# A change to a kernel

A Trainium2 kernel in raw Bass. Each change is traced through the code before it is run; then its result is given, and at the end why.

## The inputs

From the reference program:

~~~python
D_MODEL = 1024
BATCH = 1
SEQ = 256
DEPTH = 1
MEM_LEN = 256
EPS = 1e-6
S5_WIDTH = 512
S5_GROUP = 16
S5_GROUPS = S5_WIDTH // S5_GROUP
S5_STATE = 64
SGU_WIDTH = 1024
SGU_HEADS = 8
SGU_HEAD_DIM = SGU_WIDTH // SGU_HEADS
CHUNK = 128
XATTN_HEADS = 4
XATTN_HEAD_DIM = D_MODEL // XATTN_HEADS
D_FF = ((8 * D_MODEL // 3 + 255) // 256) * 256
OFF_U = S5_WIDTH
OFF_V = OFF_U + SGU_WIDTH
OFF_GA = OFF_V + SGU_WIDTH
OFF_GB = OFF_GA + D_MODEL
IN_COLS = OFF_GB + D_MODEL
DEPTH_2 = 2
GRID_W = 64
CTX_LEN = 256
HEAD_DIM = 64
BRANCH_WIDTH = D_MODEL // 2
FOURIER_GROUP_DIM = 64
FOURIER_GROUPS = BRANCH_WIDTH // FOURIER_GROUP_DIM
CONV_WIDTH = BRANCH_WIDTH
CONV_KERNEL = 31
GQA_Q_HEADS = BRANCH_WIDTH // HEAD_DIM
GQA_GROUP = 4
GQA_KV_HEADS = GQA_Q_HEADS // GQA_GROUP
DIFF_QK_DIM = HEAD_DIM
DIFF_V_DIM = 2 * HEAD_DIM
DIFF_HEADS = BRANCH_WIDTH // DIFF_V_DIM
N_BRANCH = 4
FFN_HIDDEN = -(-8 * D_MODEL // (3 * 256)) * 256
ROPE_BASE = 10000.0
Q_BLOCK = 128
LN_EPS = 1e-5
def setup_inputs(seed=0):
    out = dict(first_inputs(seed))
    for name, value in second_inputs(seed + 1).items():
        if name != "x":
            out[name + "_2"] = value
    return out
def setup_inputs(seed=0):
    import zlib
    import numpy as np
    out = dict(_drawn_inputs(seed))
    spreads = {}
    factors = {'mix_norm_g': 4.762,
     's5_lam_re': 8.0,
     's5_lam_im': 3.506,
     's5_log_step': 3.547,
     's5_b_re': 4.925,
     's5_b_im': 4.935,
     's5_c_re': 4.946,
     's5_c_im': 4.872,
     'sgu_ln_g': 8.0,
     'sgu_ln_b': 8.0,
     'sgu_bias': 7.574,
     'xattn_norm_g': 8.0,
     'mem_norm_g': 8.0,
     'ffn_norm_g': 3.892,
     'norm_mix_2': 8.0,
     'conv_b_2': 8.0,
     'conv_ln_g_2': 8.0,
     'conv_ln_b_2': 8.0,
     'q_norm_2': 8.0,
     'k_norm_2': 8.0,
     'lam_q1_2': 4.222,
     'lam_k1_2': 3.076,
     'lam_q2_2': 3.802,
     'lam_k2_2': 5.47,
     'diff_norm_2': 8.0,
     'norm_ffn_2': 6.851,
     'final_norm_2': 2.904}
    for name, (base, spread) in spreads.items():
        noise = np.random.default_rng([zlib.crc32(name.encode()), seed]).standard_normal(out[name].shape)
        drawn = base * np.exp(spread * noise) if base else spread * noise
        out[name] = __import__('jax').numpy.asarray(drawn.astype(out[name].dtype))
    for name, factor in factors.items():
        out[name] = (out[name] * factor).astype(out[name].dtype)
    return out
~~~

## The kernel

This version passes the check below. Parts that the changes do not touch are left out, as marked.

~~~python
from contextlib import ExitStack
import concourse.bass as bass
from concourse import mybir
import numpy as np
F32 = mybir.dt.float32
F32R = mybir.dt.float32r
ALU = mybir.AluOpType
ACT = mybir.ActivationFunctionType
AX = mybir.AxisListType
P = 128
T = 256
D = 1024
DC = D // P
HALF = 512
HC = HALF // P
# ... lines 16 to 34 left out
COLS = {}
def _place_columns():
    at = 0
    for name, rows in (("mix_norm_g", 8), ("mem_norm_g", 8), ("xattn_norm_g", 8), ("ffn_norm_g", 8),
                       ("final_norm_g", 8), ("norm_mix_2", 16), ("norm_ffn_2", 16), ("final_norm_2", 8),
                       ("c_2", 8), ("c_ctx_2", 8), ("s5_d", 4), ("conv_b_2", 8), ("conv_ln_g_2", 8),
                       ("conv_ln_b_2", 8)):
        COLS[name] = at
        at += rows
    return at
NVEC = _place_columns()
FFN_BEHIND = {"c0": ("", "c0"), "x1": ("x1",)}
def schedule():
# ... lines 48 to 51 left out
    for p in ("c0", "x0", "c1", "x1"):
        if p == "c1":
            s += [(p + "kv", 1), (p + "dk", 2)] + feed_forward("x0") + [(p + "dv", 2)]
        else:
            s += [(p + k, n) for k, n in (
                ("conv_u", 2), ("conv_g", 2), ("four", 2), ("q", 2), ("kv", 1), ("dq", 2), ("dk", 2), ("dv", 2),
                ("gate0", 4), ("proj0", 2), ("gate1", 4), ("proj1", 2), ("gate3", 4), ("proj3", 2),
# ... lines 59 to 61 left out
    return s
ROW_KIND = ("proj_a", "ffn_down")
BANKS = {"proj0": ((0, 1), (2, 3)), "gate1": ((0,), (1,), (2,), (0,)), "proj1": ((1, 2), (0, 1)),
# ... lines 65 to 70 stand in the diff
def _number_units():
    at, uses = 0, [0] * 4
    for name, n in schedule():
        FIRST[name], COUNT[name], BANK_USES[name] = at, n, list(uses)
        at += n
        if name[2:] in BANKS:
            for k, banks in enumerate(BANKS[name[2:]]):
                UNIT_USES[name, k] = [(b, uses[b]) for b in banks]
                uses = [x + (b in banks) for b, x in enumerate(uses)]
# ... lines 80 to 83 left out
        else:
            uses = [x + (n - b + 3) // 4 for b, x in enumerate(uses)]
# ... lines 86 to 88 left out
def early_order():
# ... lines 90 to 92 left out
    for b, n in enumerate((4, 3, 3, 4, 3, 3, 4, 4)):
# ... lines 94 to 99 left out
EARLY_AT = {x: i for i, x in enumerate(EARLY)}
DENSE_AT = {x: i for i, x in enumerate([x for x in EARLY if x[0] != "ada"])}
# ... lines 102 to 119 left out
def build(nc, t, out, consts):
    ctx = ExitStack()
    with ctx:
        def sb(name, shape, dt=F32):
            return ctx.enter_context(nc.sbuf_tensor(name, shape, dt))
        def sem(name):
            return ctx.enter_context(nc.semaphore(name))
# ... lines 127 to 167 left out
        cols = sb("cols", [P, NVEC])
# ... lines 169 to 178 left out
        rstd = sb("rstd", [P, T])
        m = sb("m", [P, DC, T])
        gate = sb("gate", [P, DC, T])
# ... lines 182 to 188 left out
        with over:
            b_high = over.enter_context(nc.sbuf_tensor("b_high", [P, HC, T], F32R))
            again = ExitStack()
            with again:
                b_sq = again.enter_context(nc.sbuf_tensor("b_sq", [P, HC, T], F32))
            b_rest = over.enter_context(nc.sbuf_tensor("b_rest", [P, HC, T], F32R))
            again = ExitStack()
            with again:
                work = again.enter_context(nc.sbuf_tensor("work", [P, 9216], F32))
            work_r = over.enter_context(nc.sbuf_tensor("work_r", [P, 9216], F32R))
# ... lines 199 to 206 left out
        acc = work[:, 2176:3200].rearrange("p (c t) -> p c t", c=HC)
# ... lines 208 to 216 left out
        out_high, out_rest = (work_r[:, i:i + 2048].rearrange("p (c t) -> p c t", c=DC) for i in (0, 2048))
# ... lines 218 to 240 left out
        def kind_of(key):
            return key if key == "mem" else key[2:]
# ... lines 243 to 271 left out
        L = ctx.enter_context(nc.psum_tensor("L", [P, 4, 512], F32))
# ... lines 273 to 276 left out
        landed = [sem(f"landed{i}") for i in range(RAW)]
        high_ready, rest_ready, unit_done = sem("high_ready"), sem("rest_ready"), sem("unit_done")
        early_done, early_out = sem("early_done"), sem("early_out")
        ident_in, x_in, mem_in, ctx_in, masks_in, rows_in, braw_in, craw_in = [
            sem(x) for x in ("ident_in", "x_in", "mem_in", "ctx_in", "masks_in", "rows_in", "braw_in", "craw_in")]
        params_turned, params_out, tokens_turned, blocks_turned, blocks_out, mod_turned, sgu_turned, sgu_w_out = [
            sem(x) for x in ("params_turned", "params_out", "tokens_turned", "blocks_turned", "blocks_out", "mod_turned",
                             "sgu_turned", "sgu_w_out")]
        s5_pow, n_again_high, n_again = sem("s5_pow"), sem("n_again_high"), sem("n_again")
        x_out, s5_cblk, s5_add, ln_centred = sem("x_out"), sem("s5_cblk"), sem("s5_add"), sem("ln_centred")
        mid_in = [sem(f"mid_in{i}") for i in range(2)]
        fill_in = [sem(f"fill_in{i}") for i in range(2)]
        mid_done, fill_done, late_rows_in = sem("mid_done"), sem("fill_done"), sem("late_rows_in")
        bank_free = [sem(f"bank_free{i}") for i in range(4)]
        consts_in, params_in = sem("consts_in"), sem("params_in")
        sgu_in, dft_in, lam_in = sem("sgu_in"), sem("dft_in"), sem("lam_in")
        flats_set, dve_step, act_step, pool_step = sem("flats_set"), sem("dve_step"), sem("act_step"), sem("pool_step")
        turned, turned_out = sem("turned"), sem("turned_out")
        sq_ready, sum_ready, ms_ready, root_ready, scaled, n_high_ready, n_ready = [
            sem(x) for x in ("sq_ready", "sum_ready", "ms_ready", "root_ready", "scaled", "n_high_ready", "n_ready")]
        ada_row, ada_rows_in, mod_ready = sem("ada_row"), sem("ada_rows_in"), sem("mod_ready")
        silu_ready = sem("silu_ready")
        s5_act_in, s5_act, s5_coef_rows, s5_coef, s5_blk, s5_tab = [
            sem(x) for x in ("s5_act_in", "s5_act", "s5_coef_rows", "s5_coef", "s5_blk", "s5_tab")]
        s5_bt, s5_bu, s5_rot, s5_scan, s5_w, s5_y, s5_yout, xa_ready = [
            sem(x) for x in ("s5_bt", "s5_bu", "s5_rot", "s5_scan", "s5_w", "s5_y", "s5_yout", "xa_ready")]
        gelu_y, branch_ready, glu_sig, merged = [
            sem(x) for x in ("gelu_y", "branch_ready", "glu_sig", "merged")]
        ln_sum, ln_sq, ln_root, ln_ready, sgu_mm, sgu_out, m_split = [
            sem(x) for x in ("ln_sum", "ln_sq", "ln_root", "ln_ready", "sgu_mm", "sgu_out", "m_split")]
        h_ready, q_ready, k_ready, v_ready, scores, neg_max, expd, probs, probs_T, probs_T_high, attended, o_ready = [
            sem(x) for x in ("h_ready", "q_ready", "k_ready", "v_ready", "scores", "neg_max", "expd", "probs",
                             "probs_T", "probs_T_high", "attended", "o_ready")]
        probs_T_rest, op_high, op_rest = sem("probs_T_rest"), sem("op_high"), sem("op_rest")
        up_act, hid_ready = sem("up_act"), sem("hid_ready")
        z_ready, four1, four1c, four2 = sem("z_ready"), sem("four1"), sem("four1c"), sem("four2")
        conv_a, conv_sig, conv_step, conv_st, conv_stc, conv_root, conv_n = [
            sem(x) for x in ("conv_a", "conv_sig", "conv_step", "conv_st", "conv_stc", "conv_root", "conv_n")]
# ... lines 315 to 321 stand in the diff
        lam_dot, lam_exp = sem("lam_dot"), sem("lam_exp")
        stored, spilled, restored = sem("stored"), sem("spilled"), sem("restored")
        block = ctx.enter_context(nc.Block())
        def col(name, c, n=1):
            return cols[:, COLS[name] + c:COLS[name] + c + n]
# ... lines 327 to 352 left out
        def ahead_high(act, u, last):
# ... lines 354 to 389 left out
        def evacuated(eng, name):
            for b in range(4):
                eng.wait_ge(bank_free[b], after(name, b))
# ... lines 393 to 404 left out
        def ended_at(key, i):
            return [(name, k) for name, k, q in quarters_at(key, i) if q == 3]
        TASKS = {}
# ... lines 408 to 491 left out
        def _(sp):
# ... lines 493 to 547 left out
            def load(u, src, dst=None):
# ... lines 549 to 553 left out
                sp.dma_start(raw[:, slot, :] if dst is None else dst, src).then_inc(landed[slot], 16)
# ... lines 555 to 621 left out
        def _(pool):
            n = [0]
            def link(ins):
                n[0] += 1
                ins.then_inc(pool_step, 1)
                pool.wait_ge(pool_step, n[0])
# ... lines 628 to 651 left out
            def make_table(b):
# ... lines 653 to 670 left out
                pool.sem_inc(s5_tab, 1)
# ... lines 672 to 684 left out
            def other_halves(i, dst, x):
                for b in range(4):
                    pool.dma_start(dst[32 * b:32 * (b + 1)], x[32 * (b ^ 1):32 * (b ^ 1) + 32]).then_inc(half_in[i], 16)
# ... lines 688 to 698 left out
            def doubled_keys(p):
                pool.wait_ge(qk_n, NUM_OF[p] + 1)
                if p in ROPE_OF:
                    pool.wait_ge(d_rot, 4 * ROPE_OF[p] + 4)
                at = T * PASSES[NUM_OF[p]][2]
# ... lines 704 to 709 stand in the diff
                        rotation_operands(key[:2], ROPE_OF[key[:2]])
                    doubled_keys(key[:2])
                for at in range(-1, len(TASKS[key])):
                    for what, h, _, done in SPLITS[key, at]:
                        src = operand(key, what, h)
# ... lines 715 to 720 stand in the diff
                    pool.wait_ge(ada_row, 6)
                    rows_to_columns(pool, 5, late_rows_in)
# ... lines 723 to 727 left out
        def _(pe):
            mm = nc.tensor.matmul
            def begin(u, banks):
                pe.wait_ge(rest_ready, u.count(1))
                for b, n in banks:
                    if not isinstance(n, int) or n > 0:
                        pe.wait_ge(bank_free[b], n)
# ... lines 735 to 737 left out
            def product(dst, wh, wr, xh, xr, first, last, skip=False, weights_move=False):
                ops = ((wh, xh), (wh, xr), (wr, xh)) if not weights_move else ((wh, xh), (wr, xh), (wh, xr))
                for i, (w, x) in enumerate(ops):
                    a, b = (x, w) if weights_move else (w, x)
                    ins = mm(dst, a, b, start=first and i == 0, stop=last and i == 2, skip_group_check=skip)
# ... lines 743 to 823 left out
            def acc_linear(name, xh, xr, before={}):
# ... lines 825 to 828 left out
                def other_banks():
                    for b in range(2, 4):
                        pe.wait_ge(bank_free[b], BANK_USES[name][b])
# ... lines 832 to 862 left out
            def attention(key, before, parts_of, values_of, beside={}, clear={}, between=None, ahead=None):
# ... lines 864 to 945 left out
            def early_cols(x, acts, chunk=None):
                w, bank = early_begin(x)
# ... lines 948 to 958 left out
            def early_rows(x, acts):
                w, bank = early_begin(x)
# ... lines 961 to 1036 left out
            pe.wait_ge(params_in, 16 * (len(COLS) + 1 + 4 + 2 * LAYERS))
            nc.tensor.transpose(L[:, 0, 0:NVEC], par[0:NVEC, 0:P], ident[0:NVEC, 0:NVEC])
# ... lines 1039 to 1051 left out
            ins.then_inc(s5_bt, 1)
            pe.wait_ge(s5_coef, 1)
            token_sums(1, 3)
# ... lines 1055 to 1061 stand in the diff
            pe.wait_ge(s5_blk, 6)
            for q in range(4):
                pe.wait_ge(blocks_out, q + 1)
# ... lines 1065 to 1117 left out
            def turn_modulation(l, bank):
# ... lines 1119 to 1121 left out
                nc.tensor.transpose(M[:, bank, 0:96], ada_rows[0:96, l, :], ident[0:96, 0:96]).then_inc(mod_turned, 1)
# ... lines 1123 to 1146 left out
            cols_linear("mem_o", before={2: lambda: pe.wait_ge(ada_row, ADA_GROUPS)}, chunk=split_chunk(2), xh=out_high, xr=out_rest)
# ... lines 1148 to 1159 left out
            for num, (p, l, s) in enumerate(PASSES):
# ... lines 1161 to 1181 left out
                def q_sums():
# ... lines 1183 to 1188 left out
                    ins.then_inc(qn_sum, 1)
                def turn_v():
                    evacuated(pe, p + "kv")
                    if full:
                        pe.wait_ge(qn_root, nf + 1)
# ... lines 1194 to 1226 left out
                def head_read(k):
                    pe.wait_ge(o_ready, NHEADS[p + "diff"] - DIFF_HEADS + k)
# ... lines 1229 to 1240 left out
                attention(p + "diff", p + "proj0", lambda h, mp, qt: head_parts(HEAD * mp, qt),
                          lambda h, bank: [(bank[:, 0:T], slice(0, P))],
                          {0: lambda: conv_sums(1, acc), 6: lambda: conv_sums(2, b_sq), 14: lambda: head_sums(0)},
                          {0: lambda: pe.wait_ge(conv_n, 3 * nf + 1), 1: lambda: pe.wait_ge(conv_n, 3 * nf + 2),
# ... lines 1245 to 1263 left out
        def _(act):
            A = nc.scalar.activation
            def linear(name, one, beside={}, start=0, until={}):
                def step(u, j, k):
# ... lines 1268 to 1270 left out
                    if one is not None:
                        act.wait_ge(unit_done, u.count(1))
                        ins = one(j, k, u)
                        if ins is not None:
                            ins.then_inc(bank_free[k % 4], 1)
# ... lines 1276 to 1278 left out
            def out_to(name, dst, func=ACT.Copy, scale=1.0, beside={}, start=0):
                linear(name, lambda j, k, u: A(dst[:, 2 * j:2 * j + 2, :].rearrange("p a t -> p (a t)"), L[:, k % 4, :], func,
                                               scale=scale), beside, start)
# ... lines 1282 to 1284 left out
            def squares_of(k, h, b0=0, b1=4):
# ... lines 1286 to 1289 left out
                for b in range(b0, b1):
                    if k in BEFORE_NORM:
                        act.wait_ge(bank_free[b], after(BEFORE_NORM[k], b))
                    A(m[:, 2 * b:2 * b + 2, :], h[:, 2 * b:2 * b + 2, :], ACT.Square).then_inc(sq_ready, 1)
            def root_of(k):
                if k < 2:
                    act.wait_ge(ms_ready, k + 1)
                    A(rstd[:, :], rstd[:, :], ACT.Sqrt).then_inc(root_ready, 1)
                else:
                    act.wait_ge(sum_ready, k + 1)
                    act.wait_ge(scaled, SCALED[k])
                    A(rstd[:, :], M[:, 0, 0:T], ACT.Sqrt, scale=1.0 / D, bias=flat[:, 2:3]).then_inc(root_ready, 1)
            def highs_of(k, shift, c0=0, c1=DC):
                if k not in (2, 4):
                    act.wait_ge(mod_ready, 2 if k in (8, 10, 11, 12) else 1)
                for c in range(c0, c1):
                    act.wait_ge(scaled, SCALED[k] + c + 1)
                    A(n_high[:, c, :], m[:, c, :], ACT.Identity, bias=shift(c)).then_inc(n_high_ready, 1)
# ... lines 1308 to 1314 left out
            def split_high_of(src, sem_, base, scale=1.0, b0=0, b1=4, dst=n_high):
                for b in range(b0, b1):
                    act.wait_ge(sem_, base + b + 1)
                    A(dst[:, 2 * b:2 * b + 2, :], src[:, 2 * b:2 * b + 2, :], ACT.Copy, scale=scale).then_inc(n_high_ready, 1)
            def gate_out(name, k):
                nf, at = FULL_OF[name[:2]], BRANCHES.index(name[-1])
                act.wait_ge(merged, 8 + 16 * nf + (4 * (at - 1) + k + 1 if at else 0))
                act.wait_ge(unit_done, FIRST[name] + k + 1)
                bank = BANKS[name[2:]][k][0] if at else k
                A(gate[:, 2 * k:2 * k + 2, :].rearrange("p a t -> p (a t)"), L[:, bank, :], ACT.Tanh,
                  scale=0.5).then_inc(bank_free[bank], 1)
            def unit_ended(name, k, more=True):
                if name[2:6] == "gate":
# ... lines 1328 to 1330 left out
            def attention(key, beside={}, ahead=None):
                nk = keys_of(key)[1]
                exps, (th, tr) = store_of(key)
                tasks = TASKS[key]
                def split(at, only=None):
                    for what, h, x, _ in SPLITS[key, at]:
                        if only is not None and h != only:
                            continue
# ... lines 1339 to 1344 left out
                def exponentials(i, x):
# ... lines 1346 to 1348 left out
                    if kind_of(key) == "gqa":
                        at, scale = 1, q_scale[:, x["qt"], x["h"]:x["h"] + 1]
                    else:
                        at, scale = 0, 1.0
                    A(exps[i % 3][:, 0:nk], score_bank[x["g"] % 2][:, 0:nk], ACT.Exp, bias=soft[:, x["g"] % 4, at:at + 1],
                      scale=scale, accum_out=soft[:, x["g"] % 4, 2:3]).then_inc(expd, 1)
# ... lines 1355 to 1397 left out
            for name in COLS:
# ... lines 1399 to 1409 left out
            A(rows[:, 9, :], rows[:, 7, :], ACT.Sin, scale=0.5).then_inc(s5_act, 1)
            A(rows[:, 10, :], rows[:, 3, :], ACT.Tanh, scale=0.5).then_inc(s5_act, 1)
# ... lines 1412 to 1416 left out
                A(m[:, 2 * b:2 * b + 2, :].rearrange("p a t -> p (a t)"), M[:, b, :], ACT.Square).then_inc(sq_ready, 1)
            act.wait_ge(craw_in, 16 * 2)
            act.wait_ge(masks_in, 16)
# ... lines 1420 to 1426 stand in the diff
            def ada_out(grp, src):
                if grp:
                    act.wait_ge(ada_rows_in, 16 * 8 * min(grp, 3))
# ... lines 1430 to 1435 left out
                act.sem_inc(ada_row, 1)
            def early(x):
# ... lines 1438 to 1445 left out
                bank = L[:, DENSE_AT[x] % 2, :]
                if name == "zv":
                    A(zv[:, 0, k * T:(k + 1) * T], bank[:, 0:T], ACT.Gelu_apprx_tanh, accum_out=soft[:, 0, k:k + 1])
                    A(zv[:, 1, k * T:(k + 1) * T], bank[:, T:2 * T], ACT.Gelu_apprx_tanh, accum_out=soft[:, 1, k:k + 1]).then_inc(early_out, 1)
                    return
                if name == "mem_v":
                    dst, src = mem_v[:, :, k * T:(k + 1) * T], bank.rearrange("p (a n) -> p a n", a=2)
                else:
                    to = {"xa": xaT, "zu": zu, "mem_k": mem_kT}[name]
                    dst, src = to[:, 2 * k:2 * k + 2, :].rearrange("p a t -> p (a t)"), bank
                A(dst, src, ACT.Gelu_apprx_tanh if name == "zu" else ACT.Copy).then_inc(early_out, 1)
# ... lines 1457 to 1467 left out
            def layer_norm_sums():
                act.wait_ge(ln_sum, 1)
                for a in range(2):
                    A(zv[:, a, :], zv[:, a, :], ACT.Identity, bias=stats[:, a, 1:2]).then_inc(ln_centred, 1)
# ... lines 1472 to 1509 left out
            def glu_out(j, k, u):
                for b in range(2):
                    A(ln_square[:, 512 * b:512 * (b + 1)], L[:, b, :], ACT.Sigmoid).then_inc(bank_free[b], 1)
# ... lines 1513 to 1517 left out
            act.wait_ge(merged, 4)
# ... lines 1519 to 1528 left out
            def mem_q_out(split, first):
                def rounded(j):
                    act.wait_ge(bank_free[j], after("mem_q", j))
# ... lines 1532 to 1549 left out
            def feed_forward(pre):
# ... lines 1551 to 1553 left out
                def one(j, k2, u):
# ... lines 1555 to 1563 left out
                    A(gate[:, 4 * buf:4 * buf + 2, :].rearrange("p a t -> p (a t)"), L[:, k2 % 4, :], ACT.Silu).then_inc(up_act, 1)
# ... lines 1565 to 1573 left out
                with act.Fori(0, n // 4 - 1) as i:
                    for k2 in range(4):
                        ahead_high(act, Unit(first + 4 + k2, i), UNITS)
                        if k2 % 2 == 0:
                            act.wait_ge(unit_done, Unit(first + 4 + k2, i).count(1))
                            act.wait_ge(hid_ready, base + 2 * i + 2 + k2 // 2 - 1)
                            A(gate[:, 2 * k2:2 * k2 + 2, :].rearrange("p a t -> p (a t)"), L[:, k2, :],
                              ACT.Silu).then_inc(up_act, 1)
# ... lines 1582 to 1594 left out
            for num, (p, l, s) in enumerate(PASSES):
# ... lines 1596 to 1602 left out
                def q_roots():
                    act.wait_ge(qn_sum, nf + 1)
                    A(q_scale[:, :, :].rearrange("p a h -> p (a h)"), M[:, 3, 0:16], ACT.Sqrt, scale=1.0 / HEAD, bias=flat[:, 2:3]).then_inc(qn_root, 1)
# ... lines 1606 to 1663 left out
                if not full:
                    continue
                def conv_squares():
                    act.wait_ge(conv_n, 3 * nf + 1)
                    multiplied(act, p + "proj0")
                    A(b_sq[:, :, :], acc, ACT.Square).then_inc(conv_st, 1)
                def conv_sqrt():
                    act.wait_ge(conv_n, 3 * nf + 2)
                    A(rstd[:, :], rstd[:, :], ACT.Sqrt).then_inc(conv_root, 1)
                def conv_silu():
# ... lines 1674 to 1681 stand in the diff
                    act.wait_ge(branch_ready, 2 + 4 * nf + 2)
                    A(acc[:, c, :], oT[:, c, :], ACT.Square).then_inc(on_sq, 1)
                def head_roots():
                    act.wait_ge(on_ms, 2 * nf + 2)
                    A(dq, dq, ACT.Sqrt).then_inc(on_root, 1)
                def heads_high():
                    act.wait_ge(q_ready, nf + 1)
                    multiplied(act, p + "proj1")
                    A(b_high[:, :, :], oT, ACT.Copy).then_inc(z_ready, 1)
                act.wait_ge(merged, 8 + 16 * nf)
                out_to(p + "gate0", gate, ACT.Tanh, scale=0.5)
                linear(p + "proj0", None)
                act.wait_ge(v_ready, num + 1)
                if rx is not None:
# ... lines 1696 to 1702 stand in the diff
                act.wait_ge(o_ready, NHEADS[p + "gqa"])
                multiplied(act, p + "proj3")
                A(b_high[:, :, :], og, ACT.Copy).then_inc(z_ready, 1)
                unit_ended(p + "gate2", 2)
                unit_ended(p + "gate2", 3)
                unit_ended(p + "proj2", 0)
                unit_ended(p + "proj2", 1, more=False)
                split_high_of(m, merged, 8 + 16 * nf + 12, 0.5, dst=out_high)
                if p in OUT_NORM:
                    def squares_behind_merge(k):
                        act.wait_ge(m_split, 4 * (3 + nf) + 4)
                        squares_of(k, hx if p == "c0" else hc)
                    k = OUT_NORM[p]
# ... lines 1716 to 1722 left out
            for b in range(4):
                half, a = b // 2, b % 2
                act.wait_ge(turned_out, b + 1)
                act.dma_start(out[0, a * P:(a + 1) * P, half * HALF:(half + 1) * HALF],
                              gate[:, 2 * b:2 * b + 2, :].rearrange("p a t -> p (a t)")).then_inc(stored, 16)
            act.wait_ge(stored, 16 * 4)
        @block.vector
        def _(dve):
            V = nc.vector
            n = [0]
            def link(ins):
                n[0] += 1
                ins.then_inc(dve_step, 1)
                dve.wait_ge(dve_step, n[0])
# ... lines 1737 to 1763 left out
            def norm(k, h, gain, shift, split=True, dst=None):
                inverse_root(k)
                if not split:
                    scale_chunks(h, gain, dst=dst)
# ... lines 1768 to 1775 left out
            def turn_out(h, base):
# ... lines 1777 to 1782 left out
                dve.sem_inc(h_ready, 1)
            def n_split(src, count, scale=None, b0=0, b1=4, to_high=n_high, to_rest=n_rest):
                for b in range(b0, b1):
                    dve.wait_ge(n_high_ready, count + b + 1)
                    rest, x, high = to_rest[:, 2 * b:2 * b + 2, :], src[:, 2 * b:2 * b + 2, :], to_high[:, 2 * b:2 * b + 2, :].bitcast(F32)
                    if scale is None:
# ... lines 1789 to 1795 stand in the diff
                for x, (bank, used) in enumerate(UNIT_USES[name, k]):
                    b = 2 * k + x
                    g, mm_ = (y[:, 2 * b:2 * b + 2, :].rearrange("p a t -> p (a t)") for y in (gate, m))
                    if at:
                        (gate_bank, gate_used), = UNIT_USES[owner, b]
                    else:
# ... lines 1802 to 1807 stand in the diff
                    else:
# ... lines 1809 to 1815 stand in the diff
                def one(j, k, u):
                    for o in range(2):
                        ins = V.scalar_tensor_tensor(h[:, 2 * j + o, :], L[:, k % 4, o * T:(o + 1) * T], gain(2 * j + o),
                                                     h[:, 2 * j + o, :], ALU.mult, ALU.add)
                    ins.then_inc(bank_free[k % 4], 1)
                linear(name, one, beside, until=until)
                evacuated(dve, name)
                dve.sem_inc(h_ready, 1)
            def merge_rows(name, first, beside={}):
# ... lines 1825 to 1828 left out
                for b in range(5):
                    if b < 4:
                        V.tensor_tensor(pair(m if first else gate, b), pair(gate, b), L[:, b, :], ALU.mult).then_inc(bank_free[b], 1)
                    if b:
                        dve.wait_ge(bank_free[b - 1], after(name, b - 1))
                        if first:
                            dve.sem_inc(merged, 1)
                        else:
                            V.tensor_tensor(pair(m, b - 1), pair(m, b - 1), pair(gate, b - 1), ALU.add).then_inc(merged, 1)
            def attention(key, out_of, negl=None, beside={}, ahead=None):
                nk = keys_of(key)[1]
                exps, (th, tr) = store_of(key)
                tasks = TASKS[key]
                def negative_max(x):
                    dve.wait_ge(scores, x["g"] + 1)
                    top = V.tensor_reduce(soft[:, x["g"] % 4, 0:1], score_bank[x["g"] % 2][:, 0:nk], AX.X, ALU.max, negate=True)
                    if kind_of(key) == "gqa":
# ... lines 1846 to 1935 left out
            def token_mean(k, bank):
                dve.wait_ge(sum_ready, k + 1)
                V.tensor_scalar(rstd[:, :], L[:, bank, 0:T], 1.0 / D, EPS, ALU.mult, ALU.add).then_inc(ms_ready, 1)
# ... lines 1939 to 1946 left out
            link(V.tensor_tensor(R(10), R(6), R(1), ALU.mult))
            link(V.tensor_tensor(R(9), R(9), R(10), ALU.add))
# ... lines 1949 to 1961 stand in the diff
            def power(lv):
                return doubled[:, :, lv % 4, lv // 4, :]
# ... lines 1964 to 1976 left out
            for k in range(4):
                w = 1 << k
                pc, ps = (doubled[:, i, k].rearrange("p h n -> p (h n)").unsqueeze(1).unsqueeze(3).to_broadcast((P, 2, 2 * TILES, w)) for i in range(2))
# ... lines 1980 to 1987 left out
            up = lambda x: x.unsqueeze(3).to_broadcast((P, 4, 16, 16))
            low = lambda x: x.unsqueeze(2).to_broadcast((P, 4, 16, 16))
# ... lines 1990 to 1998 left out
            dve.sem_inc(s5_pow, 1)
# ... lines 2000 to 2091 left out
            def modulation_out(l, bank):
# ... lines 2093 to 2099 left out
                dve.sem_inc(mod_ready, 1)
            dve.sem_inc(h_ready, 1)
            dve.sem_inc(h_ready, 1)
            linear("gate_b", beside={2: lambda: n_split(zu, NHIGH_EVENTS["yb"], to_high=yb_high, to_rest=yb_rest)})
            def proj_b_out(j, k, u):
                g, mm_ = (x[:, 2 * j:2 * j + 2, :].rearrange("p a t -> p (a t)") for x in (gate, m))
                if j == 0:
                    evacuated(dve, "gate_b")
                V.tensor_tensor(g, g, L[:, k, :], ALU.mult).then_inc(bank_free[k], 1)
                dve.wait_ge(bank_free[k], after("proj_b", k))
                V.tensor_tensor(mm_, mm_, g, ALU.add).then_inc(merged, 1)
# ... lines 2111 to 2148 left out
            def feed_forward(pre):
# ... lines 2150 to 2160 left out
                def pair(i, k2, gates, done):
# ... lines 2162 to 2171 left out
                    dve.sem_inc(bank_free[k2 - 1], 1)
                    dve.sem_inc(bank_free[k2], 1)
# ... lines 2174 to 2200 left out
                else:
# ... lines 2202 to 2206 left out
                    def last_chunks():
                        scale_chunks(hx, last_gain, 3, DC, hx)
                        dve.wait_ge(scaled, SCALED[6] + DC)
                        dve.sem_inc(h_ready, 1)
# ... lines 2211 to 2218 left out
                for b in range(4):
# ... lines 2220 to 2222 left out
                    ins.then_inc(bank_free[b], 1)
                evacuated(dve, name)
                dve.sem_inc(h_ready, 1)
            for num, (p, l, s) in enumerate(PASSES):
# ... lines 2227 to 2241 left out
                def q_scales():
                    dve.wait_ge(qn_root, nf + 1)
# ... lines 2244 to 2261 left out
                def taps_done():
                    dve.wait_ge(conv_step, CONV_STEPS * (nf + 1))
                    dve.sem_inc(conv_st, 1)
# ... lines 2265 to 2267 left out
                def bc(i, w):
                    return rope[:, i, :].unsqueeze(1).to_broadcast((P, w, T))
# ... lines 2270 to 2273 left out
                def rotate(i, x, other, dst):
# ... lines 2275 to 2278 left out
                    V.tensor_tensor(dst, x, other, ALU.add).then_inc(d_rot, 1)
# ... lines 2280 to 2287 left out
                def conv_centre():
                    dve.wait_ge(conv_stc, 2 * nf + 1)
                    link(V.tensor_scalar(rstd[:, :], M[:, 3, T:2 * T], -1.0 / HALF, None, ALU.mult))
                    link(V.tensor_tensor(acc, acc, rstd[:, :].unsqueeze(1).to_broadcast((P, HC, T)), ALU.add))
                    dve.sem_inc(conv_n, 1)
                def conv_mean_square():
                    dve.wait_ge(conv_stc, 2 * nf + 2)
                    V.tensor_scalar(rstd[:, :], M[:, 3, T:2 * T], 1.0 / HALF, LN_EPS, ALU.mult, ALU.add).then_inc(conv_n, 1)
# ... lines 2296 to 2304 stand in the diff
                link(V.memset(conv_in[:, :, 0:PAD], 0.0))
                V.memset(conv_in[:, :, PAD + T:2 * PAD + T], 0.0).then_inc(conv_a, 1)
                linear(p + "conv_u", beside={1: lambda: modulation_out(1, 1)} if p == "c0" else {})
# ... lines 2308 to 2312 left out
                for c in range(HC):
                    V.tensor_scalar(acc[:, c, :], conv_in[:, c, 0:T], tapc[:, l, c:c + 1], col("conv_b_2", 4 * l + c),
# ... lines 2315 to 2322 left out
                def four_merged(j, k, u):
                    merge_unit(p + "proj0", k)
# ... lines 2325 to 2334 left out
                def head_means(c):
                    dve.wait_ge(on_sum, 2 * nf + c // 2 + 1)
                    V.tensor_scalar(dq[:, c:c + 2, :].rearrange("p a t -> p (a t)"), M[:, 3, :], 1.0 / P, EPS,
                                    ALU.mult, ALU.add).then_inc(on_ms, 1)
# ... lines 2339 to 2342 left out
                def heads_normed():
                    head_normed(2)
                    dve.sem_inc(q_ready, 1)
                def heads_split():
# ... lines 2347 to 2353 stand in the diff
                attention(p + "gqa", gqa_out, None, {1: lambda: head_means(2), 4: lambda: head_normed(0),
                                                     5: heads_normed, 7: heads_split})
                dve.wait_ge(z_ready, 5 * nf + 5)
# ... lines 2357 to 2360 left out
                n_split(m[:, :, :], NHIGH_EVENTS[p], 0.5, 0, 2, out_high, out_rest)
                unit_ended(p + "proj2", 1, more=False)
                n_split(m[:, :, :], NHIGH_EVENTS[p], 0.5, 2, 4, out_high, out_rest)
# ... lines 2364 to 2372 left out
            norm(13, hx, lambda c: col("final_norm_2", c), None, split=False)
            for b in range(4):
                dve.wait_ge(turned, 4 + b + 1)
                V.tensor_copy(gate[:, 2 * b:2 * b + 2, :].rearrange("p a t -> p (a t)"), M[:, b, :]).then_inc(turned_out, 1)
_INS = [
# ... lines 2378 to 2381 left out
    "conv_b_2", "conv_ln_g_2", "conv_ln_b_2", "w_conv_2", "q_norm_2", "k_norm_2", "w_gqa_2", "lam_q1_2",
# ... lines 2383 to 2426 left out
~~~

## The check

Each version is built for the chip and then run in the instruction-level simulator with its race detector on. The run must end, and the outputs must be finite and agree with the reference within bounds. A version can fail by a data race, a semaphore race, a deadlock, NaN or inf, wrong values, a read of memory that it has not written, or a refusal by the build. The simulator fills memory that was never written with NaN and refuses most reads of bytes that still belong to an earlier tile.

## Change 1, to the kernel above

~~~diff
--- before.py
+++ after.py
@@ -65,6 +65,7 @@
          "gate3": ((2,), (0,), (1,), (2,)), "proj3": ((0, 1), (2, 0)), "gate2": ((1,), (2,), (0,), (1,)),
          "proj2": ((2, 3), (0, 1))}
 BRANCHES = ("0", "1", "3", "2")
+POOL_ADDS = ("proj1", "proj3")
 def row_kind(name):
     return name in ROW_KIND or name[2:] in ROW_KIND
 FIRST, COUNT, BANK_USES, BANK_AFTER, UNIT_USES = {}, {}, {}, {}, {}
@@ -315,7 +316,7 @@
         qk_sq, qk_sum, qk_ms, qk_root, qk_n, d_rot, kd_in = [
             sem(x) for x in ("qk_sq", "qk_sum", "qk_ms", "qk_root", "qk_n", "d_rot",
                              "kd_in")]
-        qn_sum, qn_root = sem("qn_sum"), sem("qn_root")
+        qn_sum, qn_root, conv_gated = sem("qn_sum"), sem("qn_root"), sem("conv_gated")
         sq_added, ctx_out = sem("sq_added"), sem("ctx_out")
         half_in = [sem(f"half_in_{x}") for x in ("q", "dq", "dk", "k")]
         on_sq, on_sum, on_ms, on_root = sem("on_sq"), sem("on_sum"), sem("on_ms"), sem("on_root")
@@ -704,6 +705,14 @@
                 for h in range(2):
                     for a in range(2):
                         pool.dma_start(kdup[HEAD * a:HEAD * (a + 1), h, at:at + T], qk[HEAD * h:HEAD * (h + 1), HC, :]).then_inc(kd_in, 16)
+            def add_gated(name, k):
+                if name[2:] not in POOL_ADDS:
+                    return
+                for x, (bank, used) in enumerate(UNIT_USES[name, k]):
+                    b = 2 * k + x
+                    g, mm_ = (y[:, 2 * b:2 * b + 2, :].rearrange("p a t -> p (a t)") for y in (gate, m))
+                    pool.wait_ge(bank_free[bank], used + 1)
+                    nc.gpsimd.tensor_tensor(mm_, mm_, g, ALU.add).then_inc(merged, 1)
             for key in TASKS:
                 if key[2:] == "diff":
                     if key[:2] in ROPE_OF:
@@ -715,6 +724,17 @@
                         high, rest = split_of(key, what, h)
                         pool.wait_ge(op_high, done)
                         nc.gpsimd.tensor_tensor(rest, src, high.bitcast(F32), ALU.subtract).then_inc(op_rest, 1)
+                    if kind_of(key) == "diff":
+                        ended = () if at % 2 else (at - 2, at - 1)
+                    else:
+                        ended = (at - 1,)
+                    for end in ended:
+                        for name, k in ended_at(key, end) if end >= -1 else ():
+                            add_gated(name, k)
+                last = len(TASKS[key])
+                for end in (last - 2, last - 1) if kind_of(key) == "diff" else (last - 1,):
+                    for name, k in ended_at(key, end):
+                        add_gated(name, k)
                 for k in NORMS_BEHIND.get(key, ()):
                     add_squares(k)
                 if key == "mem":
@@ -1055,7 +1075,7 @@
             pe.wait_ge(s5_cblk, 4)
             for q in range(4):
                 turn_blocks(q, "c")
-            pe.wait_ge(params_out, 4)
+            pe.wait_ge(params_out, 5)
             modulation(0)
             modulation(1)
             early_cols(("xa", 0), n_x, lambda c: pe.wait_ge(scaled, SCALED[0] + c + 1))
@@ -1420,7 +1440,7 @@
             for i in range(2):
                 for g in range(2):
                     A(cblk[:, i, :, g, :], craw[:, i, :, :], ACT.Copy, scale=masks[:, 2 * i + g:2 * i + g + 1]).then_inc(s5_cblk, 1)
-            act.wait_ge(params_out, 4)
+            act.wait_ge(params_out, 5)
             for i, name in enumerate(("c_2", "c_ctx_2")):
                 ins = A(silu_c[:, :, i], col(name, 0, DC), ACT.Silu)
             ins.then_inc(silu_ready, 1)
@@ -1674,8 +1694,12 @@
                     act.wait_ge(conv_n, 3 * nf + 3)
                     multiplied(act, p + "proj0")
                     for c in range(HC):
-                        A(acc[:, c, :], acc[:, c, :], ACT.Silu, bias=col("conv_ln_b_2", 4 * l + c)).then_inc(conv_sig, 1)
-                    act.wait_ge(conv_sig, 4 * (nf + 1))
+                        A(acc[:, c, :], acc[:, c, :], ACT.Identity, scale=col("conv_ln_g_2", 4 * l + c),
+                          bias=col("conv_ln_b_2", 4 * l + c)).then_inc(conv_sig, 1)
+                    act.wait_ge(conv_sig, 5 * nf + 4)
+                    A(b_sq[:, :, :], acc, ACT.Tanh).then_inc(conv_sig, 1)
+                def conv_high():
+                    act.wait_ge(conv_gated, nf + 1)
                     A(b_high[:, :, :], acc, ACT.Copy).then_inc(z_ready, 1)
                 def head_square(c):
                     act.wait_ge(o_ready, NHEADS[p + "diff"] - 3 + c)
@@ -1696,7 +1720,7 @@
                     act.wait_ge(d_rot, 4 * rx + 4)
                 if p != "x1":
                     act.wait_ge(spilled, 16 * (nf + 1))
-                attention(p + "diff", {2: conv_squares, 8: conv_sqrt, 10: conv_silu,
+                attention(p + "diff", {2: conv_squares, 8: conv_sqrt, 10: conv_silu, 11: conv_high,
                                        13: lambda: (head_square(0), head_square(1)), 15: lambda: head_square(2)})
                 act.wait_ge(kd_in, 64 * (num + 1))
                 attention(p + "gqa", {0: lambda: head_square(3), 3: head_roots, 6: heads_high})
@@ -1789,7 +1813,7 @@
                         V.tensor_tensor(rest, x, high, ALU.subtract).then_inc(m_split, 1)
                     else:
                         V.scalar_tensor_tensor(rest, x, scale, high, ALU.mult, ALU.subtract).then_inc(m_split, 1)
-            def merge_unit(name, k):
+            def merge_unit(name, k, adds=True):
                 i = name[-1]
                 at, owner = BRANCHES.index(i), name[:2] + "gate" + i
                 dve.wait_ge(unit_done, FIRST[name] + k + 1)
@@ -1802,6 +1826,8 @@
                         gate_bank, gate_used = b, uses(owner, b)
                     dve.wait_ge(bank_free[gate_bank], gate_used + 1)
                     V.scalar_tensor_tensor(g if at else mm_, g, 1.0, L[:, bank, :], ALU.add, ALU.mult).then_inc(bank_free[bank], 1)
+                    if not adds:
+                        continue
                     dve.wait_ge(bank_free[bank], used + 1)
                     if at:
                         V.tensor_tensor(mm_, mm_, g, ALU.add).then_inc(merged, 1)
@@ -1809,7 +1835,7 @@
                         dve.sem_inc(merged, 1)
             def unit_ended(name, k, more=True):
                 if name[2:6] == "proj":
-                    merge_unit(name, k)
+                    merge_unit(name, k, adds=name[2:] not in POOL_ADDS)
                 if more:
                     ahead_rest(dve, Unit(FIRST[name] + k + 1), UNITS)
             def add_to_h(name, h, gain, beside={}, until={}):
@@ -1949,13 +1975,15 @@
             link(V.tensor_tensor(R(15), R(8), R(14), ALU.mult))
             V.tensor_tensor(R(14), R(9), R(14), ALU.mult).then_inc(s5_coef_rows, 1)
             dve.wait_ge(params_turned, 1)
-            V.tensor_copy(cols[:, :], L[:, 0, 0:NVEC]).then_inc(params_out, 1)
+            conv_cols = COLS["conv_ln_g_2"]
+            V.tensor_copy(cols[:, 0:conv_cols], L[:, 0, 0:conv_cols]).then_inc(params_out, 1)
+            V.tensor_scalar(cols[:, conv_cols:NVEC], L[:, 0, conv_cols:NVEC], 0.5, None, ALU.mult).then_inc(params_out, 1)
             V.tensor_copy(cols2[:, :], L[:, 0, P:P + 6]).then_inc(params_out, 1)
             V.tensor_copy(tapc[:, :, :], L[:, 1, 0:2 * P].rearrange("p (l k) -> p l k", l=2)[:, :, 0:TAPS * HC]).then_inc(params_out, 1)
             V.tensor_copy(b_ada[:, :, :], L[:, 1, 256:352].rearrange("p (l k) -> p l k", l=2)).then_inc(params_out, 1)
             dve.wait_ge(s5_bt, 1)
             V.tensor_copy(s5c, L[:, 3, 0:5 * TILES].rearrange("p (i n) -> p i n", i=5)).then_inc(s5_coef, 1)
-            dve.wait_ge(params_out, 4)
+            dve.wait_ge(params_out, 5)
             dve.wait_ge(root_ready, 1)
             link(V.reciprocal(L[:, 1, 0:T], rstd[:, :]))
             scale_chunks(hx, lambda c: col("mix_norm_g", c), dst=n_x, root=L[:, 1, 0:T])
@@ -2296,9 +2324,10 @@
                 def conv_scale():
                     dve.wait_ge(conv_root, nf + 1)
                     link(V.reciprocal(rstd[:, :], rstd[:, :]))
-                    for c in range(HC):
-                        link(V.scalar_tensor_tensor(acc[:, c, :], acc[:, c, :], col("conv_ln_g_2", 4 * l + c), rstd[:, :], ALU.mult, ALU.mult))
-                    dve.sem_inc(conv_n, 1)
+                    V.tensor_tensor(acc, acc, rstd[:, :].unsqueeze(1).to_broadcast((P, HC, T)), ALU.mult).then_inc(conv_n, 1)
+                def conv_gate():
+                    dve.wait_ge(conv_sig, 5 * nf + 5)
+                    V.scalar_tensor_tensor(acc, b_sq[:, :, :], 1.0, acc, ALU.add, ALU.mult).then_inc(conv_gated, 1)
                 def conv_split():
                     dve.wait_ge(z_ready, 5 * nf + 3)
                     b_split(acc)
@@ -2347,7 +2376,7 @@
                     dve.wait_ge(z_ready, 5 * nf + 4)
                     b_split(oT)
                 attention(p + "diff", lambda h_, bank: V.tensor_copy(oT[:, h_, :], bank[:, 0:T]), lam[:, l, 5:6],
-                          {1: conv_centre, 7: conv_mean_square, 9: conv_scale, 11: conv_split, 15: lambda: head_means(0)})
+                          {1: conv_centre, 7: conv_mean_square, 9: conv_scale, 11: conv_gate, 12: conv_split, 15: lambda: head_means(0)})
                 def gqa_out(h_, bank):
                     a = HEAD * (h_ % 2)
                     return V.tensor_copy(og[a:a + HEAD, h_ // 2, :], bank[0:HEAD, 0:T])
~~~

### Trace

**Step 1. The hunks in order.**
- `POOL_ADDS = ("proj1", "proj3")` is added.
- Semaphore `conv_gated` is added.
- Pool gets `add_gated`, on `gate`, `m`, `bank_free` and `merged`, called inside the task loop and after it.
- PE, ACT and DVE waits on `params_out` go from 4 to 5.
- ACT: Silu on `acc` becomes four Identity ops plus one Tanh into `b_sq`. `b_high` is now written by `conv_high` at step 11.
- DVE: `merge_unit` gets `adds`. `unit_ended` passes False for the two names.
- DVE: the copy to `cols` splits at `COLS["conv_ln_g_2"]`, and the tail is scaled by 0.5.
- DVE: `conv_scale` loses the gain, `conv_gate` is new at 11, and `conv_split` moves from 11 to 12.

**Step 2. The column split.** Rows before `conv_ln_g_2`: 4·8 + 8 + 16 + 16 + 8 + 8 + 8 + 4 + 8 = 108. The gain is at 108 to 115, the bias at 116 to 123, and `NVEC` is 124. Only those two vectors are halved, and `conv_b_2` (100 to 107) is not. The two writes cover 0:108 and 108:124, so every byte is written. The source is bank 0 of `L`, one PSUM input, with an fp32 SBUF output: legal.

**Step 3. `params_out`.** Increments are now two for `cols`, then `cols2`, `tapc`, `b_ada`: five. The three printed waits all ask for 5. Could another wait ask for an intermediate count? None is printed; left-out lines cannot be judged.

**Step 4. The arithmetic.** With x the normalised value, Identity gives y/2 = x·g/2 + b/2. Tanh gives tanh(y/2), and `scalar_tensor_tensor(acc, b_sq, 1.0, acc, add, mult)` gives (tanh(y/2) + 1)·y/2 = y·sigmoid(y). That is Silu. For large negative y the residual is about one rounding of 1 times y/2, which is small in absolute terms.

**Step 5. Counts on `conv_sig`.** Per full pass there are 4 Identity increments and 1 Tanh. For nf = 0 the ACT wait is 4, Tanh makes 5, and DVE waits for 5. For nf = 1 these are 9, 10, 10; for nf = 2, 14, 15, 15. The fourth Identity alone cannot meet DVE's wait. `conv_gated` reaches nf + 1, and `conv_high` waits for that.

**Step 6. `conv_scale`.** The reciprocal is linked before the multiply reads `rstd`. The multiply carries the `conv_n` increment itself, so ACT's `wait_ge(conv_n, 3 * nf + 3)` sees landed data. Removing four links changes only a running count that `link` computes itself.

**Step 7. The bytes of `b_sq`.** It is allocated and released before `b_rest`, so both share bytes. Tanh writes there. Is the PE read of the squares finished? The chain runs `conv_stc` 2nf+2, `conv_mean_square`, `conv_n` 3nf+2, `conv_sqrt`, `conv_root`, `conv_scale`, `conv_n` 3nf+3, then ACT. Proj0's reads of `b_rest` are covered by `multiplied(act, p + "proj0")`, kept in `conv_silu`. The next `b_rest` writer is `b_split(acc)`, behind `z_ready` 5nf+3, raised by `conv_high` after `conv_gated`, hence after the read of `b_sq`. The alias closes.

**Step 8. `acc` and `b_high`.** `conv_gate` overwrites `acc` in place after Tanh has read it (`conv_sig` 5nf+5). `b_high` is still written after proj0's reads. `head_square` overwrites `acc` at 13 behind `branch_ready`; its increment is not printed.

**Step 9. A cycle between ACT and DVE?** DVE 11 needs ACT 10. ACT 11 needs DVE 11. DVE 12 needs ACT 11. The same-number link, ACT 11 on DVE 11, is tighter than the old pattern of one step apart. It would close a cycle only if DVE needs something ACT issues after its callback 11 to reach its own 11. The positions of the callbacks inside `attention`, and where PE starts proj1, are left out. ACT's exponential of a task depends on DVE's maximum for it, and DVE's maxima run before the consumption of results, so the printed lines show no cycle.

**Step 10. Coverage of Pool's adds.** For "diff" (16 tasks from 4 heads, 2 maps, 2 blocks), odd `at` does nothing, because -1 % 2 is 1. At 0 come -2 (skipped) and -1, at 2 come 0 and 1, at 14 come 12 and 13, and the tail takes 14 and 15. For "gqa", at 0 comes -1, at 15 comes 14, and the tail takes the last. Every ended unit is met once, in order. ACT's units after gqa are only gate2 2, 3 and proj2 0, 1, so proj3 ends inside. Other unit names return at the `POOL_ADDS` test.

**Step 11. Pool's data.** DVE's multiply writes `g` and increments `bank_free[bank]`; Pool waits for `used + 1`, the same count DVE waited for. `m` from proj0 was written earlier on DVE's strict FIFO, so the same increment covers it. The next writer of `gate` is `gate_out`, behind `merged`, now raised by Pool after its read. All operands are fp32 SBUF; the Trainium skill's PSUM page bars GpSimd from PSUM, and no PSUM is touched. Each Pool add works on independent bytes for a given b; proj3 re-reads `m` per partition on the same core, behind a later gate chain through `merged`.

**Step 12. Two engines on `merged`.** DVE raises 1 to 4 (proj0), Pool 5 to 12, DVE 13 to 16, relative to 8 + 16nf. Could DVE's first proj2 add come before Pool's proj3 b = 2 and stand in for 11? Proj2 unit 0 uses banks 2 and 3. Bank 2 was last used by gate2 k = 1, which waits for 10, so b = 0 and 1 are done. Adds b = 2 and 3 are not forced by banks: `z_ready` 5nf+5 is raised before ACT's gate2 2. Another chain is needed.

**Step 13. That chain.** The `z_ready` copy waits for every gqa head in `o_ready`. Those heads need operands whose rest halves Pool makes in its own queue. Between proj3 and the end of gqa come gate2 0 and 1, eight quarters, so proj3 ends several tasks early. If Pool's split for the last head follows its proj3 adds, they are ordered. `SPLITS` is not printed, so this stays open, though plausible.

**Step 14. Can Pool stall PE?** Each call runs the splits of `at` before waiting on units ended earlier, and DVE's multiply depends on `unit_done` and a gate needing only earlier merges. No backward dependency appears.

**Step 15. Weighing.** Arithmetic, counts, aliases and coverage close. The riskiest new access is Pool's read-modify-write of `m`, closed against DVE's multiply by `pool.wait_ge(bank_free[bank], used + 1)` and against the next gate by the `merged` wait. The remaining danger is a semaphore race on `merged` between proj3 and proj2, resting on unseen split positions, then the tight link at step 11. The forecast is a pass.

Verdict before the run: it passes the check (chance of passing: 69 in 100).

### Result

The version failed with a semaphore race.

~~~text
SemaphoreRace: DVE (I-20753) increments semaphore 182:merged from 20 to 21 and is not ordered after Activation (I-16760)'s wait for it >= 19, which can be met by Pool (I-1115) (incremented it to 19) and also by this update: on hardware the wait may pass after either.
~~~

## Trying a fix

Step 12 found this race, and step 13 left it open. With nf = 0, Activation's wait for 19 is gate2's k = 2, Pool's update to 19 is proj3's b = 2, and DVE's 20 to 21 is proj2's first add, which must follow Pool's 20.

~~~diff
--- before.py
+++ after.py
@@ -1829,4 +1829,6 @@
                     if not adds:
                         continue
+                    if name[2:] == "proj2" and b == 0:
+                        dve.wait_ge(merged, 8 + 16 * nf + 12)
                     dve.wait_ge(bank_free[bank], used + 1)
                     if at:
~~~

The wait for 8 + 16 * nf + 12 puts DVE's four proj2 increments after all eight of Pool's, so none can stand in for those that the gate2 waits count. Pool's adds need only DVE multiplies issued earlier, so no cycle shows. `nf` is read at the call, likely within the same pass. The Pool side of proj1 already follows DVE's proj0 increments through `bank_free`. A hidden fault later in the run is the main remaining risk. Chance of passing: 85 in 100.

The patched version passed the check.

The run confirms the cause and cure in the simulator; the patched version was not run on a chip. The wait keeps Pool's adds, giving up overlap of proj2's first add with Pool's proj3 tail. For the reported wait alone, an order after Pool's 19 would do; the order after Pool's 20 also covers the wait of gate2 `k` = 3, which counts 20. "need only DVE multiplies" omits `pool.wait_ge(op_high, done)`. `nf`'s pass rests on left-out lines.

## Why change 1 failed

The deciding rule is the race detector's: an increment that a wait did not count is safe when it is ordered after the wait, or after the increments that the wait counted. Before the change DVE alone raised `merged`, and its increments for proj3 and proj2, all on its compute instructions, came in program order, which gave the second order for free.

On hardware a premature pass would let Tanh overwrite `gate` before Pool has finished reading it; whether the timing ever allows that is not shown.

The trace in hindsight. Step 12 asked whether the first proj2 add could "stand in for 11", and showed that neither the banks nor `z_ready` forces Pool's adds `b` = 2 and 3 first. Step 13 then looked for a Pool-to-DVE chain through the split operands and called it "plausible" without a line, and step 15 forecast a pass. Such a chain would have been enough, since it orders DVE's add behind the increments that the wait counts. The report shows that it does not hold, and the patched version supplies that order with one direct wait. Printed code already showed two engines raising `merged` with no wait of DVE on Pool's count. A guessed chain should not have outweighed that.

Step 11 called the next gate write safe "behind `merged`, now raised by Pool after its read". For gate2 that assumed that only Pool's increment could meet the wait, the very point left open in step 13. Step 15 repeats the error where it calls Pool's access closed "against the next gate by the `merged` wait".

To carry over. When some increments of a counting semaphore move to another engine, check at each handover, back to the old engine as well, that the later producer's increments are ordered after the earlier producer's increments that a wait counts, or after that wait; a former single producer whose increments are all on its compute instructions gave that for free.
